# Transformer layers with recurrent mixers, attention blocks and gated feed-forward networks

A Trainium2 kernel in Tile, and a series of changes to it. Each change is traced through the code, then its result is given.

The kernel keeps the residual `x` in SBUF as four tiles of 128 tokens and runs phases for feed-forward, mixing, per-layer gating and a second attention block, each phase with its own pools. A norm scales each token tile, transposes it and stores it as a rounded part `xh` and a remainder `xl`; `mm3` forms each product from three matmuls on such pairs. `fast_pair` multiplies two weight tiles by the input with seven block products in place of eight, summing in three PSUM banks. `proj_n8` holds eight PSUM banks for an output projection and works on the first token tiles of the next norm during its own last token tile. Weights stream through small rings of buffers, and the framework's dependency tracking on tiles, in the order of the code, sets every wait between engines.

## The kernel

This version passes the check below. Parts that the changes do not touch are left out, as marked.

~~~python
import math
from contextlib import ExitStack, contextmanager
import numpy as np
import concourse.bass as bass
import concourse.tile as tile
from concourse import mybir
F32 = mybir.dt.float32
F32R = mybir.dt.float32r
BF16 = mybir.dt.bfloat16
I32 = mybir.dt.int32
AF = mybir.ActivationFunctionType
ALU = mybir.AluOpType
AX = mybir.AxisListType
PSUM = bass.MemoryType.PSUM
S, D, DFF, DEPTH = 512, 1024, 2816, 2
NT, P = 4, 128
KD, KF = D // P, DFF // P
EPS = 1e-6
KAPPA = math.exp(-0.5)
NEG = -1e30
def _const_table():
    f = np.float32
# ... lines 23 to 41 left out
    c["invf"] = np.broadcast_to(np.tile(inv.astype(f), NT), (P, 8 * NT))
# ... lines 43 to 59 left out
def _offsets(table):
    off, o = {}, 0
    for k, v in table.items():
        off[k] = (o, v.shape[1])
        o += v.shape[1]
    return off, o
C_OFF, C_N = _offsets(CONST)
C2_OFF, C2_N = _offsets(CONST2)
PV_OFF, PV_N = _offsets({k: np.zeros((1, n)) for k, n in (
    ("mu", 8), ("w0", 2), ("a0", 2), ("kk", 2), ("ka", 2), ("rk", 2), ("conv", 16))})
RW_OFF, RW_N = _offsets({k: np.zeros((1, n)) for k, n in (
    ("lnw", 256), ("lnb", 256), ("mnorm", 256), ("sinks", 8), ("ib", 4), ("fb", 4))})
GAINS = ["ln_ffn1_pre", "ln_ffn1_post", "ln_mix_pre", "ln_mix_post", "ln_ffn2_pre", "ln_ffn2_post",
# ... lines 73 to 77 left out
    def chans(v):
        return v.reshape(-1, P).T
# ... lines 80 to 87 left out
    def t_chunks(w):
        return c(w.reshape(KD, P, -1, P).transpose(2, 1, 0, 3))
    def n_chunks(w):
        return c(w.reshape(-1, P, w.shape[1]).transpose(1, 0, 2))
    def halves(w):
        return c(w.reshape(-1, P, 2, 512).transpose(2, 1, 0, 3))
# ... lines 94 to 120 left out
def staggered(gens, depth, lag):
    todo, live = list(gens), []
    since = lag
    while todo or live:
        if todo and len(live) < depth and (since >= lag or not live):
            live.append(todo.pop(0))
            since = 0
# ... lines 128 to 140 left out
                    live.remove(s)
                    break
LAG, EARLY, OTHERS, DELTA, SLIDING, MLSTM = 24, 1, 2, 1, 1.3, 1
FIRST = 2
class Kernel:
    def __init__(self, tc, io, out):
        self.tc, self.nc, self.io, self.out = tc, tc.nc, io, out
        self.order = list("ABCD")
        self.rings = {}
        self.norming = None
        self.stats = []
    def setup(self, es):
        tc, nc = self.tc, self.nc
        pool = lambda n, b, **k: es.enter_context(tc.tile_pool(name=n, bufs=b, **k))
        self.const = pool("const", 1)
        self.wr = pool("wr", 3)
        self.ws = pool("ws", 3)
        self.t4 = pool("t4", 7)
        self.t2 = pool("t2", 2)
        self.sg = pool("sg", 4)
        self.ps = pool("ps", 1, space=PSUM)
        self.x = self.const.tile([P, NT, D], F32, name="x")
        self.ct = self.const.tile([P, 2416], F32, name="consts")
        def early_x(t):
            nc.sync.dma_start(self.x[:, t], self.io["x"][t * P:(t + 1) * P])
        early_x(0)
        nc.sync.dma_start(self.ct[:, 0:P], self.io["consts"][:, 0:P])
        early_x(1)
        self.late = [lambda: early_x(2), lambda: early_x(3),
                     lambda: nc.sync.dma_start(self.ct[:, P:C_N], self.io["consts"][:, P:])]
        xh = self.const.tile([P, KD * S + 48], F32R, name="xh")
        self.mhalf = self.const.tile([P, 16], F32, name="mhalf")
        xl = self.const.tile([P, KD * S + 48], F32R, name="xl")
        self.cos = self.const.tile([P, NT, 8], F32, name="cos")
        self.sin = self.const.tile([P, NT, 8], F32, name="sin")
        self.const.tile([P, 16], F32, name="pad")
        self.places = [[z[:, o:o + KD * S].rearrange("p (k n) -> p k n", k=KD) for z in (xh, xl)] for o in (0, 48)]
        nc.gpsimd.memset(self.mhalf, -0.5)
    @contextmanager
    def phase(self, name):
        with self.tc.tile_pool(name="sm_" + name, bufs=1) as self.sm:
            with self.tc.tile_pool(name=name, bufs=1) as pool:
                yield pool
    def c(self, name):
        o, n = C_OFF[name]
        return self.ct[:, o:o + n]
    @property
    def ident(self):
        return self.c("ident")
    def ring(self, **rings):
        for name, tags in rings.items():
            self.rings[name] = [0, list(tags)]
    def bank(self, ring, shape=(P, 512)):
        r = self.rings[ring]
        tag = r[1][r[0] % len(r[1])]
        r[0] += 1
        return self.ps.tile(list(shape), F32, tag=tag, name=f"ps{ring}", bufs=2)
    def mm_ps(self, shape=(P, 512)):
        return self.bank("mm", shape)
    def tr_ps(self, shape=(P, 512)):
        return self.bank("tr", shape)
    def gain(self, i):
        g = self.t4.tile([P, D], F32, tag="t4", name="gain")
        self.nc.gpsimd.dma_start(g, self.io["gains"][i].partition_broadcast(P))
        return g
    def small(self, n=1, tag=None):
        bufs = 4 if tag or n > 1 else 8
        tag = tag or f"s{n}"
        return self.sm.tile([P, n], F32, tag=tag, name=tag, bufs=bufs)
    def gsmall(self, n=1, tag="s1"):
        return self.sg.tile([P, n], F32, tag=tag, name=tag)
    def rsqrt(self, out, in_, scale, add, tag="rs"):
        nc = self.nc
        n = in_.shape[-1]
        m = self.gsmall(tag=tag) if n == 1 else self.small(n, tag=f"rs{n}")
        nc.vector.tensor_scalar(m, in_, scale, add, ALU.mult, ALU.add)
        nc.gpsimd.tensor_tensor(out, m, self.mhalf[:, :n], ALU.pow)
    def split(self, h, l, src):
        self.rounded = self.nc.scalar.copy(h, src)
        self.nc.vector.tensor_sub(l, src, h.bitcast(F32))
    def split_w(self, src, shape):
        h = self.ws.tile(shape, F32R, tag="wh", name="wh")
        l = self.ws.tile(shape, F32R, tag="wl", name="wl")
        self.split(h, l, src)
        return h, l
    def mm3(self, out, a, b, start, stop, **kw):
        mm = self.nc.tensor.matmul
        mm(out, a[0], b[0], start=start, stop=False, **kw)
        mm(out, a[0], b[1], start=False, stop=False, **kw)
        mm(out, a[1], b[0], start=False, stop=stop, **kw)
    def norm_begin(self):
        if self.norms and not self.norming:
            i, fast = self.norms.pop(0)
            self.norming = [self.gain(i), 0]
            self.xh, self.xl = self.places[fast]
            self.raw = [self.t4.tile([P, 4, 256], F32, tag="t4", name="raw") for _ in range(2)] if fast else None
    def norm_square(self, t):
        xn, ssq = self.t4.tile([P, D], F32, tag="t4", name="xn"), self.gsmall(tag="xss")
        self.nc.scalar.activation(xn, self.x[:, t], AF.Square, accum_out=ssq)
        return xn, ssq
    def norm_scale(self, xn, ssq):
        r = self.gsmall(tag="xr")
        self.rsqrt(r, ssq, 1.0 / D, EPS, "xrs")
        return xn, r
    def norm_token(self):
# ... lines 246 to 249 left out
        self.norming[1] = t + 1
        xn, r = self.stats.pop(0) if self.stats else self.norm_scale(*self.norm_square(t))
        self.scaled = nc.vector.scalar_tensor_tensor(xn, self.x[:, t], r, gain, ALU.mult, ALU.mult)
        ps = []
# ... lines 254 to 263 left out
    def load_late(self):
        while self.late:
            self.late.pop(0)()
    def norm_t(self):
        self.load_late()
        self.norm_begin()
        while self.norming[1] < NT:
            self.norm_token()
        self.norming = None
        return self.xh, self.xl
    def norm_fast(self):
        self.norm_begin()
        ps = []
        self.first_copy = None
        if self.late:
            for t in range(NT):
                if t > 1:
                    self.late.pop(0)()
                sq = self.norm_square(t)
                if t:
                    ps.append(self.norm_token())
                    if t == 1:
                        self.first_copy = self.rounded.ins
                    with self.tc.issue_after(self.scaled.ins):
                        self.stats.append(self.norm_scale(*sq))
                else:
                    self.stats.append(self.norm_scale(*sq))
        while self.norming[1] < NT:
            ps.append(self.norm_token())
        self.norming = None
        return (self.xh, self.xl), ps[-2:]
    @contextmanager
    def in_turn(self, ins):
        if ins is None:
            yield
        else:
            with self.tc.issue_after(ins):
                yield
    def fast_parts(self, pool, ps, keep=False):
        nc = self.nc
        self.load_late()
        part = lambda x, q, a: x[:, 4 * q:4 * q + 4, 256 * a:256 * a + 256]
        both = lambda q, a: (part(self.xh, q, a), part(self.xl, q, a))
        raw = self.raw
        room = lambda i: pool.tile([P, 1088], F32R, tag=f"T{i}", name="ts")[:, 48:1072].rearrange(
            "p (k n) -> p k n", k=4)
        ts = [[room(2 * i + j) for j in range(2)] for i in range(3)]
        for t, (p0, p1) in enumerate(ps):
            cs = slice(t * P, (t + 1) * P)
            r0, r1 = raw[0][:, :, cs], raw[1][:, :, cs]
            two = self.t4.tile([P, 2, 4, P], F32, tag="t4", name="two")
            nc.vector.tensor_sub(two[:, 0], p0, r0)
            nc.vector.tensor_sub(two[:, 1], p1, two[:, 0])
            nc.vector.tensor_sub(r0, two[:, 1], r0)
            nc.vector.tensor_sub(r1, r1, two[:, 1])
            for (h, l), src in zip(ts, (two[:, 0], two[:, 1], r0)):
                self.split(h[:, :, cs], l[:, :, cs], src)
        t4 = both(0, 1)
        if keep:
            t4 = [room(6 + j) for j in range(2)]
        def late():
            self.split(*t4, raw[1])
            return t4
        return [both(0, 0), both(1, 0), ts[1], ts[0], ts[2], both(1, 1), late]
    def ahead(self, jobs):
        got = jobs[0][0]()
        for (_, do), after in zip(jobs, jobs[1:] + [None]):
            rest = do(got)
            got = after[0]() if after else None
            rest()
    def load_t(self, ch):
        raw = self.wr.tile([P, KD, P], F32, tag="raw", name="raw")
        self.nc.sync.dma_start(raw, ch)
        return self.split_w(raw, [P, KD, P])
    def tile_t(self, xs, w, take):
        p = self.mm_ps()
        for cs in slice(0, 256), slice(256, 512):
            for k in range(KD):
                self.mm3(p[:, cs], (w[0][:, k], w[1][:, k]), (xs[0][:, k, cs], xs[1][:, k, cs]), k == 0, k == KD - 1)
        return lambda: take(p)
    def fast_weights(self, w1, w2):
        nc = self.nc
        r1, r2 = [self.wr.tile([P, 2, 4, P], F32, tag="raw", name="raw") for _ in range(2)]
        for r, w in ((r1, w1), (r2, w2)):
            nc.sync.dma_start(r.rearrange("p a k n -> p (a k n)"), w.rearrange("p k n -> p (k n)"))
        sub = nc.vector.tensor_sub
        ws = []
        def block(src):
            h = self.ws.tile(list(src.shape), F32R, tag="wh", name="wh")
            l = self.ws.tile(list(src.shape), F32R, tag="wl", name="wl")
            for i in range(src.shape[1]):
                nc.scalar.copy(h[:, i], src[:, i])
                ws.append((h[:, i], l[:, i]))
            sub(l, src, h.bitcast(F32))
        block(r1)
        s = self.t4.tile([P, 2, 4, P], F32, tag="t4", name="s")
        nc.vector.tensor_add(s[:, 1], r2[:, 0], r2[:, 1])
        sub(s[:, 0], s[:, 1], r1[:, 0])
        block(s)
        z = self.t4.tile([P, 2, 4, P], F32, tag="t4", name="z")
        sub(z[:, 0], r1[:, 0], r2[:, 0])
        sub(z[:, 1], r1[:, 1], s[:, 0])
        block(z)
        block(r2[:, 1:2])
        return ws
    def fast_pair(self, ws, xb, top, low):
        nc = self.nc
        if callable(xb[-1]):
            xb[-1] = xb[-1]()
        X, Y, Z = [self.bank("fast") for _ in range(3)]
        def prod(i, out, start=False):
            for k in range(4):
                self.mm3(out, (ws[i][0][:, k], ws[i][1][:, k]), (xb[i][0][:, k], xb[i][1][:, k]),
                         start and k == 0, k == 3, skip_group_check=not start)
        x, y, z = X[:, 0:256], Y[:, 0:256], Z[:, 0:256]
        a, b = slice(0, 256), slice(256, 512)
        prod(0, x, start=True)
        nc.scalar.copy(top[:, a], x)
        prod(1, y, start=True)
        nc.vector.tensor_add(top[:, a], y, top[:, a])
        prod(2, x)
        nc.scalar.copy(top[:, b], x)
        prod(3, z, start=True)
        nc.scalar.copy(low[:, b], z)
        prod(4, x)
        nc.scalar.copy(low[:, a], x)
        nc.vector.tensor_add(low[:, b], low[:, a], low[:, b])
        prod(5, z)
        nc.vector.tensor_add(top[:, b], z, top[:, b])
        prod(6, x)
        return x
    def proj_t(self, *args, **kw):
        for _ in self.proj_t_steps(*args, **kw):
            pass
    def proj_t_steps(self, xs, tiles, first=0):
        nc = self.nc
        hi, lo = xs
        todo = []
        for n, (ch, take) in enumerate(tiles):
            raw = self.wr.tile([P, KD, P], F32, tag="raw", name="raw")
            nc.sync.dma_start(raw, ch)
            w, p = self.split_w(raw, [P, KD, P]), self.mm_ps()
            if n < first:
                todo.append((w, p, take))
                if n < first - 1:
                    continue
            else:
                todo = [(w, p, take)]
            cuts = [(0, 256), (256, 512)] if n < first else [(0, 512)]
            for a, b in cuts:
                for w, p, take in todo:
                    for k in range(KD):
                        self.mm3(p[:, a:b], (w[0][:, k], w[1][:, k]), (hi[:, k, a:b], lo[:, k, a:b]),
                                 k == 0, k == KD - 1)
                        if k % 4 == 3:
                            yield
                    if b == 512:
                        take(p)
            todo = []
    def proj_n_steps(self, lhs, jobs, ahead=1):
        nc = self.nc
        todo = [(w, k) for w, _, _ in jobs for k in range(0, KD, 2)]
        pieces = []
        def load():
            while todo and len(pieces) <= ahead:
                w, k = todo.pop(0)
                raw = self.wr.tile([P, 2, w.shape[-1]], F32, tag="raw", name="raw")
                nc.sync.dma_start(raw, w[:, k:k + 2])
                pieces.append(self.split_w(raw, list(raw.shape)))
# ... lines 433 to 445 left out
    def proj_n8(self, lhs, w, kn, take, pairs, pool=None, last=4, group=3, ahead=True):
        nc = self.nc
        n = w.shape[-1]
        ps = []
        for pair in pairs:
            self.ring(one=pair)
            ps.append([self.bank("one"), self.bank("one")])
        self.order = list(pairs)
        groups, k0 = [], 0
        while k0 < kn:
            nk = min(group if k0 == 0 else (2 if kn > KD else 3), kn - last - k0) or last
            groups.append((k0, nk))
            k0 += nk
        for k0, nk in groups:
            ws = []
            for q in range(nk):
                k = k0 + q
                raw = self.wr.tile([P, n], F32, tag="raw", name="raw")
                nc.sync.dma_start(raw, w[:, k])
                room = pool(q) if last and k0 + nk == kn else None
                if room:
                    self.split(*room, raw)
                    h, l = room
                else:
                    h, l = self.split_w(raw, [P, n])
                ws.append((h, l))
            if ahead and k0 + nk == kn:
                self.norm_begin()
                self.ring(tr=pairs[0])
            for t in range(NT):
                order = [(half, q) for half in range(2) for q in range(nk)]
                if k0 + nk < kn:
                    order = [(half, q) for q in range(nk) for half in range(2)]
                for m, (half, q) in enumerate(order):
                    if ahead and k0 + nk == kn and t == NT - 1 and m % nk == 0:
                        self.norm_token()
                    cs = slice(512 * half, min(512 * half + 512, n))
                    self.mm3(ps[t][half][:, 0:cs.stop - cs.start], lhs(k0 + q, t),
                             (ws[q][0][:, cs], ws[q][1][:, cs]), k0 + q == 0, k0 + q == kn - 1)
                if k0 + nk == kn:
                    take(t, ps[t])
    def post8(self, gain, mul, room):
        nc = self.nc
        def take(t, p):
            sq, tot, r = self.gsmall(2, tag="ysq"), self.gsmall(tag="ytot"), self.gsmall(tag="yr")
            y = room(t)
            for half in range(2):
                junk = self.t2.tile([P, 512], BF16, tag="junk", name="junk", bufs=1)
                nc.scalar.activation(junk, p[half], AF.Square, accum_out=sq[:, half:half + 1])
                nc.vector.tensor_mul(y[:, half], p[half], gain[:, 512 * half:512 * half + 512])
            nc.vector.tensor_add(tot, sq[:, 0:1], sq[:, 1:2])
            self.rsqrt(r, tot, 1.0 / (D * mul * mul), EPS / (mul * mul))
            xx = self.x[:, t]
            nc.vector.scalar_tensor_tensor(xx, y.rearrange("p a n -> p (a n)"), r, xx, ALU.mult, ALU.add)
        return take
    def add_x8(self, t, p):
        for half in range(2):
            xx = self.x[:, t, 512 * half:512 * half + 512]
            self.nc.vector.tensor_add(xx, p[half], xx)
    def ffn_banks(self):
        a, b, c, d = self.order
        self.ring(tr=a + d, mm=b + c, fast=b + c + d)
        return [a, d, c, b]
    def gs(self, pool, n):
        two = pool.tile([P, 1088], F32R, tag=f"T{(2, 3, 0, 1, 4, 5)[n % 6]}", name="gs")
        return two[:, 0:S], two[:, S:2 * S]
    def ffn_out(self, pool, g, w, take, pairs):
        have = {}
        def lhs(k, t):
            if k not in have:
                h, l = self.gs(pool, len(have))
                self.split(h, l, g[k // 2][:, k % 2])
                have[k] = (h, l)
            h, l = have[k]
            return h[:, t * P:(t + 1) * P], l[:, t * P:(t + 1) * P]
        self.proj_n8(lhs, w, KF, take, pairs,
                     lambda i: [pool.tile([P, D], F32R, tag=f"g{2 * i + j}", name="wx") for j in range(2)])
    def ffn(self, l, f):
        nc, io = self.nc, self.io
        base = 8 * l + (0 if f == 1 else 4)
        with self.phase(f"ffn{l}{f}") as pool:
            pairs = self.ffn_banks()
            xs, ps = self.norm_fast()
            gpost = self.gain(base + 1)
            pool.tile([P, 32], F32, name="pad")
            g = [pool.tile([P, 2, S], F32, tag=f"g{j}", name="g") for j in range(KF // 2)]
            w = io[f"f{f}i{l}"]
            def gate(m):
                def take(p):
                    nc.scalar.activation(g[m // 2][:, m % 2], p, AF.Silu)
                return take
            def up(m):
                def take(p):
                    nc.vector.tensor_mul(g[m // 2][:, m % 2], p, g[m // 2][:, m % 2])
                return take
            tiles = []
            for m in range(KF):
                tiles += [(w[m], gate(m)), (w[KF + m], up(m))]
            with self.in_turn(self.first_copy):
                self.proj_t(xs, tiles[:2 * FIRST], first=min(3, 2 * FIRST))
            xb = self.fast_parts(pool, ps)
            def products(m, ws):
                G, low = g[m // 2][:, m % 2], self.t2.tile([P, S], F32, tag="t2", name="low")
                X = self.fast_pair(ws, xb, G, low)
                def rest():
                    nc.scalar.activation(G, G, AF.Silu)
                    nc.vector.tensor_mul(G[:, 0:256], X, G[:, 0:256])
                    nc.vector.tensor_mul(G[:, 256:512], low[:, 256:512], G[:, 256:512])
                return rest
            self.ahead([(lambda m=m: self.fast_weights(w[m], w[KF + m]), lambda ws, m=m: products(m, ws))
                        for m in range(FIRST, KF)])
            room = lambda t: pool.tile([P, 2, 512], F32, tag=f"g{8 + t % 2}", name="yb")
            self.ffn_out(pool, g, io[f"f{f}o{l}"], self.post8(gpost, 0.5, room), pairs)
    def ple(self, l):
        nc, io = self.nc, self.io
        with self.phase(f"ple{l}") as pool:
            a, b, c, d = self.order
            self.ring(tr=a, mm=d)
            pt = self.t4.tile([P, 2, S], F32, tag="t4", name="pt")
            nc.sync.dma_start(pt, io["pt"][l])
            ph = self.t4.tile([P, 2, S], F32R, tag="t4", name="ph")
            pl = self.t4.tile([P, 2, S], F32R, tag="t4", name="pl")
            self.split(ph, pl, pt)
            pool.tile([P, 32], F32, name="pad")
            pr = pool.tile([P, NT, 2, 512], F32, name="pr")
            tok = lambda t: slice(t * P, (t + 1) * P)
            hi, lo = self.norm_t()
            gpost = self.gain(8 * l + 7)
            wp = []
            for k in range(2):
                raw = self.wr.tile([P, D], F32, tag="raw", name="raw")
                nc.sync.dma_start(raw, io[f"wp{l}"][:, k])
                wp.append(self.split_w(raw, [P, D]))
            for t in range(NT):
                for half in range(2):
                    cs = slice(512 * half, 512 * half + 512)
                    p = self.mm_ps()
                    for k in range(2):
                        self.mm3(p, (ph[:, k, tok(t)], pl[:, k, tok(t)]), (wp[k][0][:, cs], wp[k][1][:, cs]),
                                 k == 0, k == 1)
                    nc.scalar.copy(pr[:, t, half], p)
            post = self.post8(gpost, 1.0, lambda t: pr[:, t])
            def gate(t, p):
                for half in range(2):
                    sg = pool.tile([P, 512], F32, tag="sg", name="sg", bufs=2)
                    nc.scalar.activation(sg, p[half], AF.Sigmoid)
                    nc.vector.tensor_mul(pr[:, t, half], sg, pr[:, t, half])
                post(t, [pr[:, t, 0], pr[:, t, 1]])
            self.proj_n8(lambda k, t: (hi[:, k, tok(t)], lo[:, k, tok(t)]), io[f"wg{l}"], KD, gate, [b, c, d, a],
                         lambda i: [pool.tile([P, D], F32R, tag=f"e{2 * i + j}", name="wx") for j in range(2)])
    def rope_tables(self):
        self.load_late()
        with self.phase("rope"):
            self.rope_tables_()
    def rope_tables_(self):
        nc = self.nc
        n = NT * 8
        pi = self.sm.tile([P, NT], I32, tag="posi", name="posi", bufs=1)
        nc.sync.dma_start(pi, self.io["pos"])
        pf = self.sm.tile([P, NT], F32, tag="posf", name="posf", bufs=1)
        nc.vector.tensor_copy(pf, pi)
        ang = self.sm.tile([P, NT, 8], F32, tag="ang", name="ang", bufs=1)
        nc.vector.tensor_tensor(ang, pf.unsqueeze(2).to_broadcast([P, NT, 8]),
                                self.c("invf").rearrange("p (t j) -> p t j", t=NT), ALU.mult)
        cnt = self.sm.tile([P, NT, 8], F32, tag="cnt", name="cnt", bufs=1)
# ... lines 611 to 620 left out
        for value, lsb, bits, steps in ((tau * 2 ** 11, 8, 6, 10), (tau, -9, 12, 4)):
            nc.vector.tensor_scalar(cnt, ang, 1.0 / value, magic, ALU.mult, ALU.add)
            nc.vector.tensor_scalar(cnt, cnt, -magic, None, ALU.add)
            for v in parts(value, bits, lsb, steps):
                if v:
                    nc.vector.scalar_tensor_tensor(ang, cnt, -v, ang, ALU.mult, ALU.add)
        top = 3.1415925
        nc.vector.tensor_scalar(ang, ang, top, -top, ALU.min, ALU.max)
        nc.scalar.activation(self.sin, ang, AF.Sin)
        neg = cnt
        nc.vector.tensor_scalar(neg, ang, -1.0, None, ALU.mult)
        nc.vector.tensor_tensor(ang, ang, neg, ALU.max)
        nc.vector.tensor_scalar(ang, ang, -1.0, math.pi / 2, ALU.mult, ALU.add)
        nc.scalar.activation(self.cos, ang, AF.Sin)
    def mix(self, l):
        nc, io, tc = self.nc, self.io, self.tc
        V, A, T, G = nc.vector, nc.scalar, nc.tensor, nc.gpsimd
        tok = lambda t: slice(t * P, (t + 1) * P)
        with self.phase(f"mix{l}") as pool:
            tl = lambda name, shape, dt=F32: pool.tile(list(shape), dt, tag=name, name=name)
            pv = tl("pv", [P, 40])
            nc.sync.dma_start(pv[:, 0:PV_N], io[f"pv{l}"])
            rows = tl("rows", [P, 800])
            nc.gpsimd.dma_start(rows[:, 0:RW_N], io[f"rw{l}"][0].partition_broadcast(P))
            lora = tl("lora", [P, 512])
            nc.sync.dma_start(lora, io[f"lora{l}"])
            def vec(name, i=0):
                o, _ = PV_OFF[name]
                return pv[:, o + i:o + i + 1]
            def row(name):
                o, n = RW_OFF[name]
                return rows[:, o:o + n]
            vecs = tl("vecs", [P, 24])
            omu, hb, oka = vecs[:, 0:8], vecs[:, 8:12], vecs[:, 16:18]
            V.tensor_scalar(omu, pv[:, PV_OFF["mu"][0]:PV_OFF["mu"][0] + 8], -1.0, 1.0, ALU.mult, ALU.add)
            V.tensor_scalar(hb, pv[:, PV_OFF["w0"][0]:PV_OFF["w0"][0] + 4], 0.5, None, ALU.mult)
            V.tensor_scalar(oka, pv[:, PV_OFF["ka"][0]:PV_OFF["ka"][0] + 2], -1.0, 1.0, ALU.mult, ALU.add)
            b0, b1, b2, b3 = self.order
            self.ring(tr=b0, mm=b1 + b2 + b0, D=b3)
            xs = self.norm_t()
            u = {}
            X = {}
            for pair in (("xwa", "xg"), ("cs", "a"), ("kk", "t1")):
                x2 = self.t4.tile([P, 2, S], F32, tag="t4", name="x2")
                X[pair[0]], X[pair[1]] = x2[:, 0], x2[:, 1]
            def shift(mt, tag):
                def take(p):
                    t = X[tag] if tag in X else tl(tag, [P, S])
                    A.activation(t, p, AF.Copy, scale=omu[:, mt:mt + 1])
                    V.scalar_tensor_tensor(t[:, 1:], p[:, 0:S - 1], vec("mu", mt), t[:, 1:], ALU.mult, ALU.add)
                    u[mt] = t
                return take
            w = io[f"wr{l}"]
            vt = [None, None]
            VN = self.t4.tile([P, NT, 256], F32, tag="t4", name="VN")
            def shift_v(i):
                def take(p):
                    shift(4 + i, "t1")(p)
                    q = self.bank("D", (P, NT, P))
                    for t in range(NT):
                        T.transpose(q[:, t], u[4 + i][:, tok(t)], self.ident)
                    A.copy(VN[:, :, i * P:(i + 1) * P], q)
                return take
# ... lines 684 to 691 left out
            PL = tl("PL", [P, 2, 8])
            bon = tl("bon", [P, 2, 8])
            ab = []
            def prepare():
# ... lines 696 to 702 left out
                for i in range(2):
# ... lines 704 to 735 left out
                    rst = self.t2.tile([2, S], F32, tag="t2", name="rst")
# ... lines 737 to 761 left out
            def group(t):
                tag = "AB"[t % 2]
                reg = pool.tile([P, 5, 4, P], F32, tag=f"reg{t % 2}", name="reg")
# ... lines 765 to 771 left out
                def grams(e, *pairs):
                    p = self.bank(tag, (P, len(pairs), 2, P))
                    for n, (a, b) in enumerate(pairs):
                        for i in range(2):
                            T.matmul(p[:, n, i], hd[2 * i + e][a], hd[2 * i + e][b])
                    return p
# ... lines 778 to 789 left out
                BK = pool.tile([P, 2, 256], F32, tag="BK", name="BK", bufs=2)
# ... lines 791 to 832 left out
                QT = Tt[:, 0:2]
# ... lines 834 to 840 left out
                GT, HH = Tt[:, 2:4], AN[:, 0:2]
# ... lines 842 to 856 left out
                for c in range(2):
# ... lines 858 to 861 left out
                    new = pool.tile([P, 2, 64], F32, tag="state", name="state", bufs=4)
# ... lines 863 to 915 left out
                z = pool.tile([P, 2, 2, P], F32R, tag=f"g{t}", name="yr")
# ... lines 917 to 923 left out
            def take_kv(t, p):
                A.copy(qk[t][:, 512:640], p[:, 0:128])
                A.copy(va[:, t], p[:, 128:256])
                V.tensor_copy(iff[:, t], p[:, 256:264])
            def take_vo(t, p):
                v1 = vo[t][:, 0:260].rearrange("p (h d) -> p h d", h=4)
                G.memset(v1[:, :, 64:65], 1.0)
                A.copy(v1[:, :, 0:64], p[:, 0:256].rearrange("p (h d) -> p h d", h=4))
                o = vo[t][:, 260:516]
                A.activation(o, p[:, 256:512], AF.Tanh, scale=0.5)
                V.tensor_scalar(o, o, 0.5, 0.5, ALU.mult, ALU.add)
            conv = {}
            def take_conv(j, tag):
                def take(p):
                    c = X[tag]
                    wv = lambda tap: vec("conv", 4 * tap + j)
                    A.activation(c, p, AF.Copy, scale=wv(3))
                    for tap in (2, 1, 0):
                        s = 3 - tap
                        V.scalar_tensor_tensor(c[:, s:], p[:, 0:S - s], wv(tap), c[:, s:], ALU.mult, ALU.add)
                    th = self.t2.tile([P, S], F32, tag="t2", name="th")
                    A.activation(th, c, AF.Tanh, scale=0.5)
                    V.scalar_tensor_tensor(c, th, 1.0, c, ALU.add, ALU.mult)
                    conv[j] = c
# ... lines 948 to 959 left out
            def early():
                yield from prepare()
                yield from staggered([group(0), group(1)], 2, LAG)
# ... lines 963 to 969 left out
            post = self.post8(gpost, 1.0, lambda t: self.t4.tile([P, 2, 512], F32, tag="t4", name="yb"))
            def lhs2(k, t):
                src, j = (ya[t], k) if k < 4 else (ym[t], k - 4) if k < 6 else (yr[t], k - 6)
                return src[0][:, j], src[1][:, j]
            def room(i):
                if i < 2:
                    two = pool.tile([P, 2, D], F32R, tag=f"reg{i}", name="wx")
                    return two[:, 0], two[:, 1]
            self.proj_n8(lhs2, io[f"wo{l}"], KD, post, [b0, b3, b1, b2], room, group=2)
    def _bon(self, bon, t):
        b = self.small(4, tag="bon4")
        self.nc.vector.tensor_copy(b.rearrange("p (i h) -> p i h", i=2), bon[:, :, 2 * t:2 * t + 2])
        return b.unsqueeze(2).to_broadcast([P, 4, 64])
    def sliding(self, pool, qk, va, sinks, out):
        nc = self.nc
        V, A, T, G = nc.vector, nc.scalar, nc.tensor, nc.gpsimd
        kt = [self.t4.tile([P, 2, S], F32R, tag="t4", name="kt") for _ in range(2)]
        for t in range(NT):
# ... lines 988 to 991 left out
            tmp = [self.sm.tile([P, 10, 8], F32, tag=f"rp{j}", name="rp", bufs=1) for j in range(3)]
# ... lines 993 to 998 left out
            qs = self.ws.tile([P, 8, 2, 64], F32, tag="wh", name="qs")
# ... lines 1000 to 1003 left out
            ks = self.t2.tile([P, 2, 2, 2, 64], F32, tag="t2", name="ks")
# ... lines 1005 to 1015 left out
            qT = self.ws.tile([P, 8, P], F32R, tag="wl", name="qT")
# ... lines 1017 to 1027 left out
            for half in range(2):
                Pt = self.ws.tile([P, 4, 256], F32, tag="wh", name="Pt")
# ... lines 1030 to 1050 left out
            for half in range(2):
# ... lines 1052 to 1056 left out
                for j in range(2):
# ... lines 1058 to 1061 left out
                    PT = self.ws.tile([P, 2, 2, P], F32, tag="wl", name="PT")
# ... lines 1063 to 1076 left out
            y = self.t2.tile([P, 8, 64], F32, tag="t2", name="ay")
# ... lines 1078 to 1085 left out
    def mlstm(self, pool, X, conv, vo, iff, row, out):
        nc = self.nc
        V, A, T, G = nc.vector, nc.scalar, nc.tensor, nc.gpsimd
        sm = lambda tag, shape: self.sm.tile(shape, F32, tag=tag, name=tag, bufs=1)
# ... lines 1090 to 1108 left out
        Gr, ar, Mr = X["xwa"][0:4], X["xg"][0:4], pool.tile([4, S], F32, tag="lora", name="mM")
        ones = self.t2.tile([4, S], F32, tag="t2", name="ones")
# ... lines 1111 to 1124 left out
        hm = self.t4.tile([P, NT, 256], F32, tag="t4", name="hm")
        for h in range(4):
# ... lines 1127 to 1132 left out
            for j in range(NT):
                n = S - j * P
                es = self.ws.tile([P, 2, S], F32, tag="wh" if j % 2 else "wl", name="es")
                E, W = es[:, 0, 0:n], es[:, 1, 0:n]
# ... lines 1137 to 1156 left out
        for t in range(NT):
            jk = self.sm.tile([P, 4, 64], F32, tag="jk", name="jk", bufs=1)
# ... lines 1159 to 1170 left out
            z = pool.tile([P, 2, 2, P], F32R, tag=f"vo{t}", name="ym")
# ... lines 1172 to 1174 left out
    def block2(self):
        nc, io, tc = self.nc, self.io, self.tc
        V, A, T, G = nc.vector, nc.scalar, nc.tensor, nc.gpsimd
        tok = lambda t: slice(t * P, (t + 1) * P)
        with self.phase("b2") as pool:
            tl = lambda name, shape, dt=F32: pool.tile(list(shape), dt, tag=name, name=name)
            c2 = tl("c2", [P, C2_N])
            nc.sync.dma_start(c2, io["consts2"])
            cc = lambda n: c2[:, C2_OFF[n][0]:C2_OFF[n][0] + C2_OFF[n][1]]
            hg = tl("hg", [P, 288])
            nc.gpsimd.dma_start(hg[:, 0:256], io["hg2"][0].partition_broadcast(P))
            b0, b1, b2, b3 = self.order
            self.ring(tr=b0)
            xs = self.norm_t()
            lhs = lambda k, t: (xs[0][:, k, tok(t)], xs[1][:, k, tok(t)])
            w = io["w2i"]
            qa, kv, qb = tl("qa", [P, NT, 512]), tl("kv", [P, NT, 256]), tl("qb", [P, NT, 512])
            kb, vb = [], []
            for j in range(2):
                for n, dst in (("kb", kb), ("vb", vb)):
                    two = tl(f"{n}{j}", [P, 2, 512])
                    dst += [two[:, 0], two[:, 1]]
            def head_stat(x, n):
                jk = self.t2.tile([P, n, 64], F32, tag="t2", name="hj")
                A.activation(jk, x, AF.Square)
                s, r = self.small(n, tag="hns"), self.small(n, tag="hnr")
                self.reduced = V.tensor_reduce(s, jk, AX.X, ALU.add)
                self.rsqrt(r, s, 1.0 / 64, EPS)
                return r
            def head_scale(x, r, gi, n):
                V.tensor_tensor(x, x, r.unsqueeze(2).to_broadcast([P, n, 64]), ALU.mult)
                V.tensor_tensor(x, x, hg[:, gi * 64:gi * 64 + 64].unsqueeze(1).to_broadcast([P, n, 64]), ALU.mult)
            def rope(x, t, n):
                cb = cc("axc")[:, t * 64:t * 64 + 64].unsqueeze(1).to_broadcast([P, n, 64])
                sb = cc("axs")[:, t * 64:t * 64 + 64]
                tmp = self.t2.tile([P, n, 64], F32, tag="t2", name="hr")
# ... lines 1211 to 1220 left out
            def take_a(t, p):
                A.copy(qa[:, t], p[0])
                A.copy(kv[:, t], p[1][:, 0:256])
            def head_norms(todo, depth=2):
                got = []
                def scale():
                    (x, gi, n, t), r = got.pop(0)
                    with tc.issue_after(self.reduced.ins):
                        head_scale(x, r, gi, n)
                    if t is not None:
                        rope(x, t, n)
# ... lines 1232 to 1249 left out
            def split_q(q, n):
                out = []
                for t in range(NT):
                    qs = pool.tile([P, 4, 2, 64], F32, tag=f"qs{t}", name="qs", bufs=2)
# ... lines 1254 to 1258 left out
            def split_k(src, dst):
                A.copy(dst[:, :, 0].bitcast(F32R), src)
                A.copy(dst[:, :, 2].bitcast(F32R), src)
                V.tensor_tensor(dst[:, :, 1].bitcast(F32R), src, dst[:, :, 0], ALU.subtract)
            def stack_q(qs, j):
                qT = pool.tile([P, S], F32R, tag="qT", name="qT", bufs=4)
# ... lines 1265 to 1269 left out
            def stack_k(ks, j):
                kT = self.t4.tile([P, 2, S], F32R, tag="t4", name="kT")
# ... lines 1272 to 1279 left out
            def prepare(kind, h):
# ... lines 1281 to 1283 left out
                if kind == 0 and h == 0:
                    ks = [z[:, t] for z in [self.t4.tile([P, 2, 2, 3, 64], F32, tag="t4", name="ks")
# ... lines 1286 to 1298 left out
                bias = self.t4.tile([P, 896], F32, tag="t4", name="bias")
# ... lines 1300 to 1302 left out
            def attend(kind, pair, ready):
# ... lines 1304 to 1307 left out
                for t in range(NT):
                    PTs = []
                    for e in range(2):
# ... lines 1311 to 1314 left out
                        Pt = self.ws.tile([P, S], F32, tag="wh", name="Pt")
# ... lines 1316 to 1328 left out
                        PT = self.ws.tile([P, NT, P], F32, tag="wl", name="PT")
# ... lines 1330 to 1340 left out
                oT = pool.tile([P, S], F32, tag="oT", name="oT")
# ... lines 1342 to 1368 left out
            for n, out in enumerate((qa, qb)):
                src = [out[:, t] for t in range(NT)]
                for t in range(NT):
                    junk = self.t2.tile([P, 512], BF16, tag="junk", name="junk", bufs=1)
# ... lines 1373 to 1377 left out
                    for j in range(4):
                        T.transpose(p[:, j], src[t][:, j * P:(j + 1) * P], self.ident)
                    self.split(xs[0][:, 4 * n:4 * n + 4, tok(t)], xs[1][:, 4 * n:4 * n + 4, tok(t)], p)
            def room(i):
                if i < 2:
                    return [pool.tile([P, D], F32R, tag=f"{n}{i}", name="wx") for n in ("kb", "vb")]
                return [self.t4.tile([P, D], F32R, tag="t4", name="wx") for _ in range(2)]
            self.proj_n8(lhs, io["w2o"], KD, self.add_x8, [b1, b2, b3, b0], room)
        with self.phase("ffn2") as pool:
            cv = pool.tile([P, 4, 56], F32, name="cv")
            nc.sync.dma_start(cv[:, :, 0:44], io["cv2"].rearrange("p (j m) -> p j m", j=4))
            pairs = self.ffn_banks()
            xs, ps = self.norm_fast()
            g = [pool.tile([P, 2, S], F32, tag=f"g{j}", name="g") for j in range(KF // 2)]
            gm = lambda m: g[m // 2][:, m % 2]
            def conv(c, p, m):
                A.activation(c, p, AF.Identity, scale=cv[:, 1, m:m + 1], bias=cv[:, 3, m:m + 1])
                V.scalar_tensor_tensor(c[:, 1:], p[:, 0:S - 1], cv[:, 0, m:m + 1], c[:, 1:], ALU.mult, ALU.add)
                V.scalar_tensor_tensor(c[:, 0:S - 1], p[:, 1:], cv[:, 2, m:m + 1], c[:, 0:S - 1], ALU.mult, ALU.add)
            def gate(m):
                def take(p):
                    conv(gm(m), p, m)
                    A.activation(gm(m), gm(m), AF.Gelu_apprx_tanh)
                return take
            def up(m):
                def take(p):
                    c = self.t2.tile([P, S], F32, tag="t2", name="cup")
                    conv(c, p, 22 + m)
                    V.tensor_mul(gm(m), c, gm(m))
                return take
            tiles = []
            for m in range(KF):
                tiles += [(io["w2u"][m], gate(m)), (io["w2u"][KF + m], up(m))]
            self.proj_t(xs, tiles[:2 * FIRST], first=min(3, 2 * FIRST))
            xb = self.fast_parts(pool, ps, keep=True)
            def products(m, ws):
                top, low = [self.t4.tile([P, S], F32, tag="t4", name=n) for n in ("top", "low")]
                X = self.fast_pair(ws, xb, top, low)
                A.copy(low[:, 0:256], X)
                def rest():
                    gate(m)(top)
                    up(m)(low)
                return rest
            todo = []
            for m in range(FIRST, KF):
                if (m - FIRST) % 3 == 2:
                    todo += [(lambda n=n: self.load_t(tiles[n][0]),
                              lambda w, n=n: self.tile_t(xs, w, tiles[n][1])) for n in (2 * m, 2 * m + 1)]
                else:
                    todo.append((lambda m=m: self.fast_weights(io["w2u"][m], io["w2u"][KF + m]),
                                 lambda w, m=m: products(m, w)))
            self.ahead(todo)
            self.ffn_out(pool, g, io["w2d"], self.add_x8, pairs)
    def store(self):
        for t in range(NT):
            self.nc.sync.dma_start(self.out[t * P:(t + 1) * P], self.x[:, t])
    def run(self, plan=None):
        with ExitStack() as es:
# ... lines 1436 to 1447 left out
def kernel(**inputs):
# ... lines 1449 to 1452 left out
    io = {k: nc.dram_tensor(k, v.shape, mybir.dt.from_np(v.dtype), kind="ExternalInput").ap()
          for k, v in arrays.items()}
    out = nc.dram_tensor("out", (S, D), F32, kind="ExternalOutput").ap()
# ... lines 1456 to 1460 left out
~~~

## The check

Each version is built for the chip and then run in the instruction-level simulator with its race detector on. The run must end, and the outputs must be finite and agree with the reference within bounds. A version can fail by a data race (a PSUM bank conflict among them), a semaphore race, a deadlock, NaN or inf, wrong values, a read of memory that it has not written, or a refusal by the build. The simulator fills memory that was never written with NaN and refuses most reads of bytes that still belong to an earlier tile. Tile gives a tile its slot at its first write; tiles of one tag take their slots in the order in which the code first writes them, while other ready work may be reordered; a deadlock over slots is found when the kernel is built.

## Change 1, to the kernel above

~~~diff
--- before.py
+++ after.py
@@ -395,7 +395,7 @@
     def proj_t(self, *args, **kw):
         for _ in self.proj_t_steps(*args, **kw):
             pass
-    def proj_t_steps(self, xs, tiles, first=0):
+    def proj_t_steps(self, xs, tiles, first=0, halves=False):
         nc = self.nc
         hi, lo = xs
         todo = []
@@ -409,7 +409,7 @@
                     continue
             else:
                 todo = [(w, p, take)]
-            cuts = [(0, 256), (256, 512)] if n < first else [(0, 512)]
+            cuts = [(0, 256), (256, 512)] if n < first or halves else [(0, 512)]
             for a, b in cuts:
                 for w, p, take in todo:
                     for k in range(KD):
@@ -542,7 +542,7 @@
             for m in range(KF):
                 tiles += [(w[m], gate(m)), (w[KF + m], up(m))]
             with self.in_turn(self.first_copy):
-                self.proj_t(xs, tiles[:2 * FIRST], first=min(3, 2 * FIRST))
+                self.proj_t(xs, tiles[:2 * FIRST], first=min(3, 2 * FIRST), halves=True)
             xb = self.fast_parts(pool, ps)
             def products(m, ws):
                 G, low = g[m // 2][:, m % 2], self.t2.tile([P, S], F32, tag="t2", name="low")
@@ -1408,7 +1408,7 @@
             tiles = []
             for m in range(KF):
                 tiles += [(io["w2u"][m], gate(m)), (io["w2u"][KF + m], up(m))]
-            self.proj_t(xs, tiles[:2 * FIRST], first=min(3, 2 * FIRST))
+            self.proj_t(xs, tiles[:2 * FIRST], first=min(3, 2 * FIRST), halves=True)
             xb = self.fast_parts(pool, ps, keep=True)
             def products(m, ws):
                 top, low = [self.t4.tile([P, S], F32, tag="t4", name=n) for n in ("top", "low")]
~~~

A new `halves` argument makes `proj_t_steps`, in its two fast-norm calls, compute every tile as two 256-column accumulation groups, where the fourth tile previously ran as one 512-column group. Two things are to be checked: whether the `start` of the second group in `p` leaves the finished sums of columns 0 to 255 intact, and whether `take(p)` runs once per tile after both groups are complete.

`mm3` passes `start` only to its first matmul, and the caller sets it at `k == 0`. For the fourth tile `cuts` is now `[(0, 256), (256, 512)]`, so the bank of `p` takes 8 x 3 = 24 matmuls on columns 0 to 255 and then 24 on columns 256 to 511. The Trainium skill's PSUM page states that a starting matmul clears the written-bits of its whole 2 KiB bank, while bytes it does not write keep their data. All 24 matmuls of the first half stand before that start, and none after it names columns 0 to 255. No later matmul of this tile consults the cleared bits there, and the finished sums stay.

`take(p)` stands under `if b == 512:` inside `for w, p, take in todo`. With `FIRST` at 2, `first` is 3: tiles 0 to 2 gather in `todo` and run together, and tile 3 gets `todo = [(w, p, take)]`. Each entry meets `b == 512` once, on its second cut, with 48 matmuls behind it. The read of all 512 columns depends on those writes and waits for them.

Verdict: it passes the check.

Result: the version passed the check.

## Change 2, to the kernel above

~~~diff
--- before.py
+++ after.py
@@ -320,7 +320,7 @@
                 self.split(h[:, :, cs], l[:, :, cs], src)
         t4 = both(0, 1)
         if keep:
-            t4 = [room(6 + j) for j in range(2)]
+            t4 = [pool.tile([P, 4, 256], F32R, tag=f"T{6 + j}", name="ts") for j in range(2)]
         def late():
             self.split(*t4, raw[1])
             return t4
@@ -337,9 +337,8 @@
         return self.split_w(raw, [P, KD, P])
     def tile_t(self, xs, w, take):
         p = self.mm_ps()
-        for cs in slice(0, 256), slice(256, 512):
-            for k in range(KD):
-                self.mm3(p[:, cs], (w[0][:, k], w[1][:, k]), (xs[0][:, k, cs], xs[1][:, k, cs]), k == 0, k == KD - 1)
+        for k in range(KD):
+            self.mm3(p, (w[0][:, k], w[1][:, k]), (xs[0][:, k], xs[1][:, k]), k == 0, k == KD - 1)
         return lambda: take(p)
     def fast_weights(self, w1, w2):
         nc = self.nc
~~~

The kept `T6` and `T7` tiles become plain `[P, 4, 256]` tiles without the 48-column offset, and `tile_t` runs one 512-column accumulation per tile instead of two 256-column ones. Two things are to be checked: whether the new `t4` tiles match what `late` writes and `prod` reads, and whether all columns of `xs` still hold the normalized input whenever `tile_t` reads them.

`late` runs `self.split(*t4, raw[1])`, and `raw[1]` is `[P, 4, 256]`. The two kept tiles have the same shape, so the scalar copy into `h` and the `tensor_sub` into `l` fill all 1024 columns of each. `fast_pair` calls `late` before its first product. `prod(6, x)` then reads `xb[6][0][:, k]` and `xb[6][1][:, k]` for k 0 to 3, each 256 columns wide like `x = X[:, 0:256]`. `gs` cycles through tags `T0` to `T5` only, so it never takes the slots of `T6` and `T7`.

`tile_t` reads `xs[0][:, k]` and `xs[1][:, k]`, 512 columns each, and sums 8 x 3 = 24 matmuls into the 512 fp32 columns of one bank. Only `ffn2` uses it, and there `keep=True` makes `late` write `T6` and `T7` in place of `both(0, 1)`. The other writes of `fast_parts` go to `two`, `raw` and `ts`, so no column of `xs` changes. A later norm would begin no earlier than in `proj_n8`, reached through `ffn_out` after `self.ahead(todo)` has issued every `tile_t`, so its writes wait for those reads.

Verdict: it passes the check.

Result: the version passed the check.

## Change 3, on top of change 1

~~~diff
--- before.py
+++ after.py
@@ -168,13 +168,13 @@
         early_x(1)
         self.late = [lambda: early_x(2), lambda: early_x(3),
                      lambda: nc.sync.dma_start(self.ct[:, P:C_N], self.io["consts"][:, P:])]
-        xh = self.const.tile([P, KD * S + 48], F32R, name="xh")
+        xh = self.const.tile([P, 16 + KD * S], F32R, name="xh")
         self.mhalf = self.const.tile([P, 16], F32, name="mhalf")
-        xl = self.const.tile([P, KD * S + 48], F32R, name="xl")
         self.cos = self.const.tile([P, NT, 8], F32, name="cos")
+        xl = self.const.tile([P, 16 + KD * S], F32R, name="xl")
         self.sin = self.const.tile([P, NT, 8], F32, name="sin")
-        self.const.tile([P, 16], F32, name="pad")
-        self.places = [[z[:, o:o + KD * S].rearrange("p (k n) -> p k n", k=KD) for z in (xh, xl)] for o in (0, 48)]
+        self.const.tile([P, 32], F32, name="pad")
+        self.places = [[z[:, o:o + KD * S].rearrange("p (k n) -> p k n", k=KD) for z in (xh, xl)] for o in (16, 0)]
         nc.gpsimd.memset(self.mhalf, -0.5)
     @contextmanager
     def phase(self, name):
~~~

The tiles `xh` and `xl` shrink to 16 spare columns, the small constants around them are reordered, and `places` now starts ordinary norms at column 16 and fast norms at column 0. Two things are to be checked: whether both views in `places` lie inside their tiles, and whether a `norm_token` issued within `proj_n8` writes only columns that the remaining `lhs` matmuls do not read.

`xh` and `xl` have 16 + 8 * 512 = 4112 columns each. The ordinary view spans columns 16 to 4111 and the fast view 0 to 4095, so both lie inside their tiles.

In `block2` the `w2o` call of `proj_n8` reads `xs` in the ordinary view. `KD` is 8 and `last` is 4, so its last group holds k 4 to 7. There `norm_begin` moves `self.xh` to the fast view, which `norm_fast` goes on filling. At `t == NT - 1` a `norm_token` stands before the matmuls of `m` 0. It fills token tile 0 of every row, tile columns k * 512 to k * 512 + 127. Token tile 3 of row k in the ordinary view occupies k * 512 + 400 to k * 512 + 527, so row k + 1 of the new norm covers its last 16 columns.

The write comes first in the code, so dependency tracking makes the matmuls read it. For k 4, 5 and 6, tokens 496 to 511 are multiplied with another norm's values, and `add_x8` adds the wrong sums to `self.x`.

Verdict: it gives wrong values.

Result: the version gave wrong values.

~~~text
output 0 (1, 512, 1024): relative error 2.369e-01 (under 2e-2 is asked for); farthest at (0, 504, 777): 6.677860260009766 for -28.487319946289062
~~~

## Change 4, on top of change 2

~~~diff
--- before.py
+++ after.py
@@ -141,7 +141,7 @@
                     live.remove(s)
                     break
 LAG, EARLY, OTHERS, DELTA, SLIDING, MLSTM = 24, 1, 2, 1, 1.3, 1
-FIRST = 2
+FIRST = 1
 class Kernel:
     def __init__(self, tc, io, out):
         self.tc, self.nc, self.io, self.out = tc, tc.nc, io, out
@@ -312,15 +312,14 @@
             cs = slice(t * P, (t + 1) * P)
             r0, r1 = raw[0][:, :, cs], raw[1][:, :, cs]
             two = self.t4.tile([P, 2, 4, P], F32, tag="t4", name="two")
-            nc.vector.tensor_sub(two[:, 0], p0, r0)
-            nc.vector.tensor_sub(two[:, 1], p1, two[:, 0])
-            nc.vector.tensor_sub(r0, two[:, 1], r0)
-            nc.vector.tensor_sub(r1, r1, two[:, 1])
+            nc.vector.tensor_sub(two[:, 0], r0, p0)
+            for out, a, b in ((two[:, 1], two[:, 0], p1), (r0, two[:, 1], r0), (r1, two[:, 1], r1)):
+                nc.vector.scalar_tensor_tensor(out, a, -1.0, b, ALU.mult, ALU.subtract)
             for (h, l), src in zip(ts, (two[:, 0], two[:, 1], r0)):
                 self.split(h[:, :, cs], l[:, :, cs], src)
         t4 = both(0, 1)
         if keep:
-            t4 = [pool.tile([P, 4, 256], F32R, tag=f"T{6 + j}", name="ts") for j in range(2)]
+            t4 = [room(6 + j) for j in range(2)]
         def late():
             self.split(*t4, raw[1])
             return t4
@@ -365,7 +364,7 @@
         block(z)
         block(r2[:, 1:2])
         return ws
-    def fast_pair(self, ws, xb, top, low):
+    def fast_pair(self, ws, xb, top, low, adder=None):
         nc = self.nc
         if callable(xb[-1]):
             xb[-1] = xb[-1]()
@@ -386,7 +385,7 @@
         nc.scalar.copy(low[:, b], z)
         prod(4, x)
         nc.scalar.copy(low[:, a], x)
-        nc.vector.tensor_add(low[:, b], low[:, a], low[:, b])
+        (adder or nc.vector).tensor_tensor(low[:, b], low[:, a], low[:, b], ALU.add)
         prod(5, z)
         nc.vector.tensor_add(top[:, b], z, top[:, b])
         prod(6, x)
@@ -548,8 +547,8 @@
                 X = self.fast_pair(ws, xb, G, low)
                 def rest():
                     nc.scalar.activation(G, G, AF.Silu)
-                    nc.vector.tensor_mul(G[:, 0:256], X, G[:, 0:256])
-                    nc.vector.tensor_mul(G[:, 256:512], low[:, 256:512], G[:, 256:512])
+                    for p, h in ((X, G[:, 0:256]), (low[:, 256:512], G[:, 256:512])):
+                        nc.vector.scalar_tensor_tensor(h, p, -1.0, h, ALU.mult, ALU.mult)
                 return rest
             self.ahead([(lambda m=m: self.fast_weights(w[m], w[KF + m]), lambda ws, m=m: products(m, ws))
                         for m in range(FIRST, KF)])
@@ -1383,26 +1382,28 @@
                 return [self.t4.tile([P, D], F32R, tag="t4", name="wx") for _ in range(2)]
             self.proj_n8(lhs, io["w2o"], KD, self.add_x8, [b1, b2, b3, b0], room)
         with self.phase("ffn2") as pool:
-            cv = pool.tile([P, 4, 56], F32, name="cv")
+            cv = pool.tile([P, 4, 48], F32, name="cv")
             nc.sync.dma_start(cv[:, :, 0:44], io["cv2"].rearrange("p (j m) -> p j m", j=4))
+            minus = pool.tile([P, 4, 56], F32, name="minus")
+            V.tensor_scalar(minus[:, 0:3, 0:44], cv[:, 0:3, 0:44], -1.0, None, ALU.mult)
             pairs = self.ffn_banks()
             xs, ps = self.norm_fast()
             g = [pool.tile([P, 2, S], F32, tag=f"g{j}", name="g") for j in range(KF // 2)]
             gm = lambda m: g[m // 2][:, m % 2]
-            def conv(c, p, m):
-                A.activation(c, p, AF.Identity, scale=cv[:, 1, m:m + 1], bias=cv[:, 3, m:m + 1])
-                V.scalar_tensor_tensor(c[:, 1:], p[:, 0:S - 1], cv[:, 0, m:m + 1], c[:, 1:], ALU.mult, ALU.add)
-                V.scalar_tensor_tensor(c[:, 0:S - 1], p[:, 1:], cv[:, 2, m:m + 1], c[:, 0:S - 1], ALU.mult, ALU.add)
+            def conv(c, p, m, cv_=cv):
+                A.activation(c, p, AF.Identity, scale=cv_[:, 1, m:m + 1], bias=cv[:, 3, m:m + 1])
+                V.scalar_tensor_tensor(c[:, 1:], p[:, 0:S - 1], cv_[:, 0, m:m + 1], c[:, 1:], ALU.mult, ALU.add)
+                V.scalar_tensor_tensor(c[:, 0:S - 1], p[:, 1:], cv_[:, 2, m:m + 1], c[:, 0:S - 1], ALU.mult, ALU.add)
             def gate(m):
                 def take(p):
                     conv(gm(m), p, m)
                     A.activation(gm(m), gm(m), AF.Gelu_apprx_tanh)
                 return take
-            def up(m):
+            def up(m, *cv_):
                 def take(p):
                     c = self.t2.tile([P, S], F32, tag="t2", name="cup")
-                    conv(c, p, 22 + m)
-                    V.tensor_mul(gm(m), c, gm(m))
+                    conv(c, p, 22 + m, *cv_)
+                    (G if cv_ else V).tensor_tensor(gm(m), c, gm(m), ALU.mult)
                 return take
             tiles = []
             for m in range(KF):
@@ -1411,15 +1412,15 @@
             xb = self.fast_parts(pool, ps, keep=True)
             def products(m, ws):
                 top, low = [self.t4.tile([P, S], F32, tag="t4", name=n) for n in ("top", "low")]
-                X = self.fast_pair(ws, xb, top, low)
+                X = self.fast_pair(ws, xb, top, low, G)
                 A.copy(low[:, 0:256], X)
                 def rest():
                     gate(m)(top)
-                    up(m)(low)
+                    up(m, minus)(low)
                 return rest
             todo = []
             for m in range(FIRST, KF):
-                if (m - FIRST) % 3 == 2:
+                if (m - FIRST) % 5 == 4:
                     todo += [(lambda n=n: self.load_t(tiles[n][0]),
                               lambda w, n=n: self.tile_t(xs, w, tiles[n][1])) for n in (2 * m, 2 * m + 1)]
                 else:
~~~

The change sets `FIRST` to 1, flips signs in `fast_parts` and in the consumers of the low product, adds a negated `minus` table, and moves some `ffn2` arithmetic to GpSimd. Two things are to be checked: whether every operand of the GpSimd operations lies in SBUF, and whether the signs in `two`, `r0` and `r1` fit those of the weight blocks from `fast_weights`.

GpSimd receives the `adder` sum on `low[:, a]` and `low[:, b]`, and the product in `up` on `c` and `gm(m)`. `G` reaches `fast_pair` only in `ffn2`, where `low` is a `self.t4` tile; `c` is a `self.t2` tile and `gm(m)` a pool tile. All of these lie in SBUF, and the PSUM result `X` is read by `A.copy`.

Call the halves of `w1` A and B and those of `w2` C and D. `fast_weights` is untouched, so `ws` holds A, B, C+D-A, C+D, A-C, A+B-C-D and D. `two[:, 0]` is now r0-p0, and `two[:, 1]`, computed as -two[:, 0]-p1, is p0-r0-p1. Both have changed sign, while `xb[5]`, `both(1, 1)`, is still the block that `p1` carries.

`top[:, b]` sums products 0, 2, 3 and 5. The factor of C+D there is (p0-r0-p1) + (r0-p0) - p1 = -2 p1, where a product of `w1` alone must have none. The negations added for the low half are applied to `X` and `low` in `rest`, after `top` is formed, so its columns 256 to 511 carry -2(C+D)p1 in both feed-forward forms.

Verdict: it gives wrong values.

Result: the version gave wrong values.

~~~text
output 0 (1, 512, 1024): relative error 5.653e+00 (under 2e-2 is asked for); farthest at (0, 353, 632): 396.8113708496094 for -11.258810043334961
~~~

## Change 5, on top of change 2

~~~diff
--- before.py
+++ after.py
@@ -141,6 +141,7 @@
                     live.remove(s)
                     break
 LAG, EARLY, OTHERS, DELTA, SLIDING, MLSTM = 24, 1, 2, 1, 1.3, 1
+LINE = 32
 FIRST = 2
 class Kernel:
     def __init__(self, tc, io, out):
@@ -160,7 +161,8 @@
         self.sg = pool("sg", 4)
         self.ps = pool("ps", 1, space=PSUM)
         self.x = self.const.tile([P, NT, D], F32, name="x")
-        self.ct = self.const.tile([P, 2416], F32, name="consts")
+        whole = lambda n: -(-n // LINE) * LINE
+        self.ct = self.const.tile([P, whole(C_N)], F32, name="consts")
         def early_x(t):
             nc.sync.dma_start(self.x[:, t], self.io["x"][t * P:(t + 1) * P])
         early_x(0)
@@ -168,14 +170,12 @@
         early_x(1)
         self.late = [lambda: early_x(2), lambda: early_x(3),
                      lambda: nc.sync.dma_start(self.ct[:, P:C_N], self.io["consts"][:, P:])]
-        xh = self.const.tile([P, KD * S + 48], F32R, name="xh")
+        self.xh = self.const.tile([P, KD, S], F32R, name="xh")
+        self.xl = self.const.tile([P, KD, S], F32R, name="xl")
         self.mhalf = self.const.tile([P, 16], F32, name="mhalf")
-        xl = self.const.tile([P, KD * S + 48], F32R, name="xl")
-        self.cos = self.const.tile([P, NT, 8], F32, name="cos")
-        self.sin = self.const.tile([P, NT, 8], F32, name="sin")
-        self.const.tile([P, 16], F32, name="pad")
-        self.places = [[z[:, o:o + KD * S].rearrange("p (k n) -> p k n", k=KD) for z in (xh, xl)] for o in (0, 48)]
         nc.gpsimd.memset(self.mhalf, -0.5)
+        tables = self.const.tile([P, 3 * LINE - 16], F32, name="tables")
+        self.cos, self.sin = [tables[:, 32 * i:32 * i + 32].rearrange("p (t j) -> p t j", t=NT) for i in range(2)]
     @contextmanager
     def phase(self, name):
         with self.tc.tile_pool(name="sm_" + name, bufs=1) as self.sm:
@@ -204,7 +204,7 @@
         self.nc.gpsimd.dma_start(g, self.io["gains"][i].partition_broadcast(P))
         return g
     def small(self, n=1, tag=None):
-        bufs = 4 if tag or n > 1 else 8
+        bufs = 4 if tag else 8
         tag = tag or f"s{n}"
         return self.sm.tile([P, n], F32, tag=tag, name=tag, bufs=bufs)
     def gsmall(self, n=1, tag="s1"):
@@ -232,7 +232,6 @@
         if self.norms and not self.norming:
             i, fast = self.norms.pop(0)
             self.norming = [self.gain(i), 0]
-            self.xh, self.xl = self.places[fast]
             self.raw = [self.t4.tile([P, 4, 256], F32, tag="t4", name="raw") for _ in range(2)] if fast else None
     def norm_square(self, t):
         xn, ssq = self.t4.tile([P, D], F32, tag="t4", name="xn"), self.gsmall(tag="xss")
@@ -305,9 +304,7 @@
         part = lambda x, q, a: x[:, 4 * q:4 * q + 4, 256 * a:256 * a + 256]
         both = lambda q, a: (part(self.xh, q, a), part(self.xl, q, a))
         raw = self.raw
-        room = lambda i: pool.tile([P, 1088], F32R, tag=f"T{i}", name="ts")[:, 48:1072].rearrange(
-            "p (k n) -> p k n", k=4)
-        ts = [[room(2 * i + j) for j in range(2)] for i in range(3)]
+        ts = [[pool.tile([P, 4, 256], F32R, tag=f"T{2 * i + j}", name="ts") for j in range(2)] for i in range(3)]
         for t, (p0, p1) in enumerate(ps):
             cs = slice(t * P, (t + 1) * P)
             r0, r1 = raw[0][:, :, cs], raw[1][:, :, cs]
@@ -365,7 +362,7 @@
         block(z)
         block(r2[:, 1:2])
         return ws
-    def fast_pair(self, ws, xb, top, low):
+    def fast_pair(self, ws, xb, top, low, adder=None):
         nc = self.nc
         if callable(xb[-1]):
             xb[-1] = xb[-1]()
@@ -386,7 +383,7 @@
         nc.scalar.copy(low[:, b], z)
         prod(4, x)
         nc.scalar.copy(low[:, a], x)
-        nc.vector.tensor_add(low[:, b], low[:, a], low[:, b])
+        (adder or nc.vector).tensor_tensor(low[:, b], low[:, a], low[:, b], ALU.add)
         prod(5, z)
         nc.vector.tensor_add(top[:, b], z, top[:, b])
         prod(6, x)
@@ -526,7 +523,6 @@
             pairs = self.ffn_banks()
             xs, ps = self.norm_fast()
             gpost = self.gain(base + 1)
-            pool.tile([P, 32], F32, name="pad")
             g = [pool.tile([P, 2, S], F32, tag=f"g{j}", name="g") for j in range(KF // 2)]
             w = io[f"f{f}i{l}"]
             def gate(m):
@@ -565,7 +561,6 @@
             ph = self.t4.tile([P, 2, S], F32R, tag="t4", name="ph")
             pl = self.t4.tile([P, 2, S], F32R, tag="t4", name="pl")
             self.split(ph, pl, pt)
-            pool.tile([P, 32], F32, name="pad")
             pr = pool.tile([P, NT, 2, 512], F32, name="pr")
             tok = lambda t: slice(t * P, (t + 1) * P)
             hi, lo = self.norm_t()
@@ -637,9 +632,9 @@
         tok = lambda t: slice(t * P, (t + 1) * P)
         with self.phase(f"mix{l}") as pool:
             tl = lambda name, shape, dt=F32: pool.tile(list(shape), dt, tag=name, name=name)
-            pv = tl("pv", [P, 40])
+            pv = tl("pv", [P, 2 * LINE])
             nc.sync.dma_start(pv[:, 0:PV_N], io[f"pv{l}"])
-            rows = tl("rows", [P, 800])
+            rows = tl("rows", [P, 25 * LINE])
             nc.gpsimd.dma_start(rows[:, 0:RW_N], io[f"rw{l}"][0].partition_broadcast(P))
             lora = tl("lora", [P, 512])
             nc.sync.dma_start(lora, io[f"lora{l}"])
@@ -649,7 +644,7 @@
             def row(name):
                 o, n = RW_OFF[name]
                 return rows[:, o:o + n]
-            vecs = tl("vecs", [P, 24])
+            vecs = tl("vecs", [P, LINE])
             omu, hb, oka = vecs[:, 0:8], vecs[:, 8:12], vecs[:, 16:18]
             V.tensor_scalar(omu, pv[:, PV_OFF["mu"][0]:PV_OFF["mu"][0] + 8], -1.0, 1.0, ALU.mult, ALU.add)
             V.tensor_scalar(hb, pv[:, PV_OFF["w0"][0]:PV_OFF["w0"][0] + 4], 0.5, None, ALU.mult)
@@ -1180,8 +1175,8 @@
             c2 = tl("c2", [P, C2_N])
             nc.sync.dma_start(c2, io["consts2"])
             cc = lambda n: c2[:, C2_OFF[n][0]:C2_OFF[n][0] + C2_OFF[n][1]]
-            hg = tl("hg", [P, 288])
-            nc.gpsimd.dma_start(hg[:, 0:256], io["hg2"][0].partition_broadcast(P))
+            hg = tl("hg", [P, 256])
+            nc.gpsimd.dma_start(hg, io["hg2"][0].partition_broadcast(P))
             b0, b1, b2, b3 = self.order
             self.ring(tr=b0)
             xs = self.norm_t()
@@ -1383,7 +1378,7 @@
                 return [self.t4.tile([P, D], F32R, tag="t4", name="wx") for _ in range(2)]
             self.proj_n8(lhs, io["w2o"], KD, self.add_x8, [b1, b2, b3, b0], room)
         with self.phase("ffn2") as pool:
-            cv = pool.tile([P, 4, 56], F32, name="cv")
+            cv = pool.tile([P, 4, 48], F32, name="cv")
             nc.sync.dma_start(cv[:, :, 0:44], io["cv2"].rearrange("p (j m) -> p j m", j=4))
             pairs = self.ffn_banks()
             xs, ps = self.norm_fast()
~~~

The change replaces the two overlapping `places` with one `xh` and one `xl`, resizes or drops padded tiles, joins `cos` and `sin` in `tables`, and gives some `small` tiles more buffers. Two things are to be checked: whether `norm_token` inside `proj_n8` writes only `xh` and `xl` columns with no reads left to come, and whether every read of a resized tile stays within written columns.

`proj_n8` calls `norm_token` at `t == NT - 1` of the last group, at `m` 0 and 4, since `nk` is 4 there. The two calls fill token tiles 0 and 1, columns 0 to 255 of each 512-column row. The matmuls that follow in `ple` and `block2` read `tok(3)`, columns 384 to 511. The reads of token tiles 0 to 2 stand earlier in the code, so the writes wait for them. In `ffn_out` the `lhs` reads `gs` tiles, and `lhs2` reads `ya`, `ym` and `yr`. Nothing still to be read is overwritten.

`PV_N` is 34, and the last `conv` index is 18 + 15 = 33. `consts` is read through `C_OFF`, and its two loads cover columns 0 to `C_N` - 1. `cos` and `sin` are columns 0 to 31 and 32 to 63 of the 80 in `tables`; each `AF.Sin` activation fills its 32. `hg` is loaded over all 256 columns. `cv` is loaded to column 43, where `22 + m` ends. Each `ts` tile gets two writes of 128 columns per row, filling 256. Every such read meets written bytes.

Verdict: it passes the check.

Result: the version passed the check.

## Change 6, on top of change 5

~~~diff
--- before.py
+++ after.py
@@ -334,15 +334,22 @@
         return self.split_w(raw, [P, KD, P])
     def tile_t(self, xs, w, take):
         p = self.mm_ps()
-        for k in range(KD):
-            self.mm3(p, (w[0][:, k], w[1][:, k]), (xs[0][:, k], xs[1][:, k]), k == 0, k == KD - 1)
+        for cs in slice(0, 256), slice(256, 512):
+            for k in range(KD):
+                self.mm3(p[:, cs], (w[0][:, k], w[1][:, k]), (xs[0][:, k, cs], xs[1][:, k, cs]), k == 0, k == KD - 1)
         return lambda: take(p)
     def fast_weights(self, w1, w2):
         nc = self.nc
+        flat = lambda z: z.rearrange("p k n -> p (k n)")
+        part = lambda w, q: flat(w[:, 4 * q:4 * q + 4])
         r1, r2 = [self.wr.tile([P, 2, 4, P], F32, tag="raw", name="raw") for _ in range(2)]
-        for r, w in ((r1, w1), (r2, w2)):
-            nc.sync.dma_start(r.rearrange("p a k n -> p (a k n)"), w.rearrange("p k n -> p (k n)"))
-        sub = nc.vector.tensor_sub
+        s, z = [self.t4.tile([P, 2, 4, P], F32, tag="t4", name=n) for n in "sz"]
+        nc.sync.dma_start(flat(s[:, 1]), part(w2, 0))
+        nc.sync.dma_start(flat(z[:, 0]), part(w2, 0))
+        nc.sync.dma_start(r1.rearrange("p a k n -> p (a k n)"), flat(w1))
+        nc.sync.dma_start(flat(r2[:, 1]), part(w2, 1))
+        nc.gpsimd.dma_start(flat(s[:, 1]), part(w2, 1), accum_op=ALU.add)
+        nc.gpsimd.dma_start(flat(z[:, 0]), part(w1, 0), accum_op=ALU.add)
         ws = []
         def block(src):
             h = self.ws.tile(list(src.shape), F32R, tag="wh", name="wh")
@@ -350,19 +357,15 @@
             for i in range(src.shape[1]):
                 nc.scalar.copy(h[:, i], src[:, i])
                 ws.append((h[:, i], l[:, i]))
-            sub(l, src, h.bitcast(F32))
+            nc.vector.tensor_sub(l, src, h.bitcast(F32))
         block(r1)
-        s = self.t4.tile([P, 2, 4, P], F32, tag="t4", name="s")
-        nc.vector.tensor_add(s[:, 1], r2[:, 0], r2[:, 1])
-        sub(s[:, 0], s[:, 1], r1[:, 0])
+        nc.vector.tensor_add(s[:, 0], s[:, 1], r1[:, 0])
         block(s)
-        z = self.t4.tile([P, 2, 4, P], F32, tag="t4", name="z")
-        sub(z[:, 0], r1[:, 0], r2[:, 0])
-        sub(z[:, 1], r1[:, 1], s[:, 0])
+        nc.vector.tensor_add(z[:, 1], r1[:, 1], s[:, 0])
         block(z)
         block(r2[:, 1:2])
         return ws
-    def fast_pair(self, ws, xb, top, low, adder=None):
+    def fast_pair(self, ws, xb, top, low):
         nc = self.nc
         if callable(xb[-1]):
             xb[-1] = xb[-1]()
@@ -383,7 +386,7 @@
         nc.scalar.copy(low[:, b], z)
         prod(4, x)
         nc.scalar.copy(low[:, a], x)
-        (adder or nc.vector).tensor_tensor(low[:, b], low[:, a], low[:, b], ALU.add)
+        nc.vector.tensor_add(low[:, b], low[:, a], low[:, b])
         prod(5, z)
         nc.vector.tensor_add(top[:, b], z, top[:, b])
         prod(6, x)
@@ -503,8 +506,8 @@
         self.ring(tr=a + d, mm=b + c, fast=b + c + d)
         return [a, d, c, b]
     def gs(self, pool, n):
-        two = pool.tile([P, 1088], F32R, tag=f"T{(2, 3, 0, 1, 4, 5)[n % 6]}", name="gs")
-        return two[:, 0:S], two[:, S:2 * S]
+        two = pool.tile([P, 2, S], F32R, tag=f"T{(2, 3, 0, 1, 4, 5)[n % 6]}", name="gs")
+        return two[:, 0], two[:, 1]
     def ffn_out(self, pool, g, w, take, pairs):
         have = {}
         def lhs(k, t):
~~~

The change builds the sums in `s` and `z` with accumulating DMAs and additions, removes `adder`, halves the groups in `tile_t`, and reshapes the `gs` tiles. Two things are to be checked: whether each accumulating DMA runs after the plain load of the same bytes has landed, and whether the signs of the blocks in `ws` fit the input blocks from `fast_parts` and the uses of the products.

`s[:, 1]` and `z[:, 0]` each receive `part(w2, 0)` from `nc.sync` and then an accumulating load from `nc.gpsimd` on the same bytes. The second access overlaps the first write, so dependency tracking makes the GpSimd queue wait for the plain load's semaphore. The Trainium skill's DMA page says that the full increment means the data has landed, and that accumulation belongs to GpSimd. Both sums are formed correctly.

Call the halves of `w1` A and B and those of `w2` C and D. `ws` now holds A, B, A+C+D, C+D, A+C, A+B+C+D and D. `fast_parts` is unchanged: `two[:, 0]` is p0-r0 and `two[:, 1]` is p1-two[:, 0], so these two add up to p1. `xb[5]`, `both(1, 1)`, is the block that `p1` carries.

`top[:, b]` sums products 0, 2, 3 and 5. The factor of C+D there is two[:, 1] + two[:, 0] + p1 = 2 p1. This output is a product of `w1` alone, so the factor has to be zero. Columns 256 to 511 of every `top` carry 2(C+D)p1 into `AF.Silu` or the convolution.

Verdict: it gives wrong values.

Result: the version gave wrong values.

~~~text
output 0 (1, 512, 1024): relative error 5.198e+00 (under 2e-2 is asked for); farthest at (0, 349, 318): 349.7139892578125 for -1.861919641494751
~~~
